# A change to a kernel

A Trainium2 kernel in Tile. Each change is traced through the code before it is run; then its result is given, and at the end why.

## The inputs

From the reference program:

~~~python
D_MODEL = 1024
BATCH = 1
SEQ = 1024
DEPTH = 1
CONV_WIDTH = D_MODEL
CONV_K = 3
N_Q_HEADS = 16
N_KV_HEADS = 4
HEAD_DIM = 64
ATTN_WIDTH = N_Q_HEADS * HEAD_DIM
KV_WIDTH = N_KV_HEADS * HEAD_DIM
WINDOW = 128
BLOCK = 128
N_BRANCHES = 2
EPS = 1e-6
NEG_INF = -1e30
IN_SIZES = (CONV_WIDTH, CONV_WIDTH, CONV_WIDTH, CONV_WIDTH,
            ATTN_WIDTH, KV_WIDTH, KV_WIDTH, ATTN_WIDTH,
            N_BRANCHES * D_MODEL)
IN_COLS = sum(IN_SIZES)
SPLIT_POINTS = tuple(int(c) for c in np.cumsum(IN_SIZES)[:-1])
N_MEM = 256
MIX_WIDTH = D_MODEL
POOL_WIDTH = MIX_WIDTH // 2
POOL_GROUPS = 4
POOL_GROUP_DIM = POOL_WIDTH // POOL_GROUPS
POOL_WINDOWS = (2, 4, 8, 16)
GLA_VALUE_WIDTH = MIX_WIDTH - POOL_WIDTH
GLA_KEY_WIDTH = GLA_VALUE_WIDTH // 2
GLA_HEADS = 4
GLA_DK = GLA_KEY_WIDTH // GLA_HEADS
GLA_DV = GLA_VALUE_WIDTH // GLA_HEADS
GLA_GATE_RANK = 16
GLA_GATE_NORMALIZER = 16.0
GLA_CHUNK = 64
OFF_Q = POOL_WIDTH
OFF_K = OFF_Q + GLA_KEY_WIDTH
XATTN_HEADS = 4
def setup_inputs(seed=0):
    out = dict(first_inputs(seed))
    for name, value in second_inputs(seed + 1).items():
        if name != "x":
            out[name + "_2"] = value
    return out
def setup_inputs(seed=0):
    import zlib
    import numpy as np
    out = dict(_drawn_inputs(seed))
    spreads = {}
    factors = {'q_norm_g': 8.0,
     'k_norm_g': 8.0,
     'sinks': 25.643,
     'gate_b': 8.0,
     'gk_b_2': 3.309,
     'gla_norm_w_2': 3.01,
     'norm_xattn_w_2': 8.0,
     'norm_mem_w_2': 7.201,
     'ffn_conv_b_2': 46.766,
     'norm_ffn_w_2': 8.0}
    for name, (base, spread) in spreads.items():
        noise = np.random.default_rng([zlib.crc32(name.encode()), seed]).standard_normal(out[name].shape)
        drawn = base * np.exp(spread * noise) if base else spread * noise
        out[name] = __import__('jax').numpy.asarray(drawn.astype(out[name].dtype))
    for name, factor in factors.items():
        out[name] = (out[name] * factor).astype(out[name].dtype)
    return out
~~~

## The kernel

This version passes the check below. Parts that the changes do not touch are left out, as marked.

~~~python
import numpy as np
from contextlib import ExitStack
import concourse.bass as bass
import concourse.tile as tile
from concourse import mybir
F32 = mybir.dt.float32
F32R = mybir.dt.float32r
U8 = mybir.dt.uint8
AF = mybir.ActivationFunctionType
ALU = mybir.AluOpType
AX = mybir.AxisListType
P = 128
D = 1024
NT = 1024
HT = 512
KT = 8
EPS = 1e-6
DFF = 2816
NFF = DFF // P
FF_GROUPS = ((0, 7), (7, 14), (14, 18), (18, 22))
POOL_WINDOWS = (2, 4, 8, 16)
VEC = {}
def _vec_layout():
    n = 0
    for name, w in (
        ("norm_g", 8), ("gate_b", 16), ("conv_w", 24), ("q_norm_g", 1), ("k_norm_g", 1),
        ("norm_mix", 8), ("pool_scale", 4), ("gk_b", 2), ("gla_norm", 1),
        ("norm_x", 8), ("norm_mem", 8), ("norm_ffn", 8),
        ("ffn_w", 132), ("ffn_b", 44), ("norm_fin", 8), ("sinks", 16),
    ):
        VEC[name] = n
        n += w
    VEC["_n"] = n
_vec_layout()
def _page_names():
# ... lines 36 to 45 left out
    names += [("wo", m) for m in range(KT)]
    names += [("glow",)]
    for p in range(2):
        names += [("q2", p), ("k2", p), ("v2", p, 0), ("v2", p, 1)]
    names += [("r2", i) for i in range(4)]
    names += [("p2", i) for i in range(4)]
# ... lines 52 to 61 left out
PAGES = _page_names()
PAGE = {n: i for i, n in enumerate(PAGES)}
def _stream():
    st = [("v", 0), ("v", 1)]
# ... lines 66 to 74 left out
    st += [("wo", m) for m in range(KT)] * 2
    st += [("glow",), ("p2", 0)]
    for p in range(2):
        st += [("q2", p), ("k2", p), ("v2", p, 0), ("v2", p, 1)]
    st += [("r2", 0), ("r2", 1), ("p2", 1), ("p2", 2), ("r2", 2), ("p2", 3), ("r2", 3)]
    st += [("wo2", m) for m in range(KT)] * 2
# ... lines 81 to 84 left out
    for g, (a, b) in enumerate(FF_GROUPS):
        for f in range(a, b):
            st += [("fg", f), ("fv", f)]
            if f == a and g in (1, 2):
                st += [("fd", g - 1, m) for m in range(KT)]
    st += [("fd", 2, m) for m in range(KT)]
    st += [("fd", 3, m) for m in range(KT)]
    return st
PAGE_COLS = {"glow": 128}
def build(tc, wp, vec, xT, memT, gk2, pw, cst, out, dbg=None):
    nc = tc.nc
    es = ExitStack()
    with es:
        _body(es, tc, nc, wp, vec, xT, memT, gk2, pw, cst, out, dbg)
def _body(es, tc, nc, wp, vec, xT, memT, gk2, pw, cst, out, dbg):
    cpool = es.enter_context(tc.tile_pool(name="cpool", bufs=1))
    wpool = es.enter_context(tc.tile_pool(name="wpool", bufs=2))
    hpool = es.enter_context(tc.tile_pool(name="hpool", bufs=64))
    gpool = es.enter_context(tc.tile_pool(name="gpool", bufs=8))
    tpool = es.enter_context(tc.tile_pool(name="tpool", bufs=8))
    spool = es.enter_context(tc.tile_pool(name="spool", bufs=4))
    psum = es.enter_context(tc.tile_pool(name="psum", bufs=1, space=bass.MemoryType.PSUM))
    es.enter_context(tc.manual_schedule())
    V, S, G, T = nc.vector, nc.scalar, nc.gpsimd, nc.tensor
    cnt = [0]
    def nm(s):
        cnt[0] += 1
        return f"{s}_{cnt[0]}"
    def hp(s, dt=F32, shape=(P, HT)):
        return hpool.tile(list(shape), dt, name=nm(s), tag="hp")
    def tp(s, dt=F32, shape=(P, HT)):
        return tpool.tile(list(shape), dt, name=nm(s), tag="tp")
    def pg(s, dt=F32, shape=(P, NT)):
        return gpool.tile(list(shape), dt, name=nm(s), tag="pg")
    def sm(s, shape, bufs=4):
        return spool.tile(list(shape), F32, name=nm(s), tag=s, bufs=bufs)
    def ps(tag, shape=(P, HT)):
        return psum.tile(list(shape), F32, name=nm("ps" + tag), tag=tag,
                         bufs={"mm": 3, "s": 2, "t": 2, "o": 1}[tag])
    def f(ap):
        return ap.bitcast(F32)
    def dump(name, ap):
        if dbg is not None and name in dbg:
            nc.sync.dma_start(dbg[name], ap)
    side = []
    def tick():
        W.flush()
        for g in list(side):
            if next(g, StopIteration) is StopIteration:
                side.remove(g)
    def drain():
        while side:
            tick()
    ident = cpool.tile([P, P], F32, name="ident")
    blk2 = cpool.tile([P, 2, 32], F32, name="blk2")
    mC = cpool.tile([P, P], F32, name="mC")
    ones = mC[:, 64:128]
    iC = cpool.tile([P, 2, P], U8, name="iC")
    rcnt = cpool.tile([P, 4, 16], F32, name="rcnt")
    vt = cpool.tile([P, VEC["_n"]], F32, name="vt")
    gkw = cpool.tile([16, 256], F32, name="gkw")
    nsink = cpool.tile([P, 16], F32, name="nsink")
    mhalf = cpool.tile([P, 8], F32, name="mhalf")
    def col(name, i=0, n=1):
        c = VEC[name] + i
        return vt[:, c:c + n]
    class Page:
        def __init__(self, his, los):
            self.his, self.los, self.n = his, los, 1024 // len(his)
        def __call__(self, c, n):
            i, c = c // self.n, c % self.n
            return self.his[i][:, c:c + n], self.los[i][:, c:c + n]
    class Weights:
        def __init__(self):
            self.names = _stream()
            self.raw, self.cut = {}, {}
            self.late = []
            self.nd = self.ns = self.ng = 0
        def dma(self):
            if self.nd < len(self.names):
                name = self.names[self.nd]
                n = ncols(name)
                raw = wpool.tile([P, 1024], F32, name=nm("wr"), tag="wr")
                nc.sync.dma_start(raw[:, :n], wp[PAGE[name], :, :n])
                self.raw[self.nd] = raw
                self.nd += 1
        def pf(self, spare=False):
            if self.ns < len(self.names):
                if self.ns >= self.nd:
                    self.dma()
                n = ncols(self.names[self.ns])
                raw = self.raw.pop(self.ns)
                if spare:
                    his = [hp("wsh", F32R) for _ in range(n // HT)]
                    los = [hp("wsl", F32R) for _ in range(n // HT)]
                    for i in range(n // HT):
                        c = slice(i * HT, (i + 1) * HT)
                        S.copy(his[i], raw[:, c])
                        self.late.append((los[i], raw[:, c], his[i]))
                else:
                    hi = wpool.tile([P, 1024], F32R, name=nm("wh"), tag="wh")
                    S.copy(hi[:, :n], raw[:, :n])
                    lo = wpool.tile([P, 1024], F32R, name=nm("wl"), tag="wl")
                    self.late.append((lo[:, :n], raw[:, :n], hi[:, :n]))
                    his, los = [hi], [lo]
                self.cut[self.ns] = Page(his, los)
                self.ns += 1
                while self.nd < min(self.ns + 2, len(self.names)):
                    self.dma()
        def flush(self):
            for lo, raw, hi in self.late:
                V.tensor_tensor(lo, raw, f(hi), ALU.subtract)
            self.late = []
        def get(self, name, pf=True, deep=False):
            assert self.names[self.ng] == name, (self.names[self.ng], name)
            if self.ns == self.ng:
                self.pf()
            self.flush()
            while pf and self.ns <= self.ng + (2 if deep else 1):
                self.pf(spare=deep and self.ns % 2 == 1)
            w = self.cut.pop(self.ng)
            self.ng += 1
            return w
    W = Weights()
    def ncols(name):
        if name[0] == "fd":
            a, b = FF_GROUPS[name[1]]
            return (b - a) * P
        return PAGE_COLS.get(name[0], 1024)
    def split(src, s, lo_in=None, eng=V):
        hi, lo = hp(s + "h", F32R), (lo_in or hp)(s + "l", F32R)
        S.copy(hi, src)
        eng.tensor_tensor(lo, src, f(hi), ALU.subtract)
        return hi, lo
    def mm3(out_ap, lh, ll, rh, rl, first, last):
        T.matmul(out_ap, lh, rh, start=first, stop=False)
        T.matmul(out_ap, lh, rl, start=False, stop=False)
        T.matmul(out_ap, ll, rh, start=False, stop=last)
    def dense(w, act, h, n=HT, msz=P, mid=None):
        o = ps("mm", (P, n))
        k = len(act)
        for kt in range(k):
            ah, al = act[kt][h]
            mm3(o[:msz], *w(kt * msz, msz), ah, al, kt == 0, kt == k - 1)
            if kt == k // 2 - 1:
                tick()
                if mid is not None:
                    mid()
        return o
    def both(name, act, evac):
        w = W.get(name)
        for h in range(2):
            evac(dense(w, act, h), h)
            tick()
    def first_two(na, nb, act, ea, eb):
        a = W.get(na)
        ea(dense(a, act, 0), 0)
        tick()
        b = W.get(nb, pf=False)
        eb(dense(b, act, 0), 0)
        tick()
# ... lines 246 to 251 left out
    def tokmajor(w, act, width, evac, halves=(0, 1)):
        for h in halves:
            for t2 in range(2):
                os_ = [ps("mm", (P, width)) for _ in range(2)]
                for half in range(2):
                    for i in range(2):
                        tk = slice((t2 * 2 + i) * P, (t2 * 2 + i + 1) * P)
                        for k in range(4):
                            kt = half * 4 + k
                            ah, al = act[kt][h]
                            mm3(os_[i], ah[:, tk], al[:, tk], *w[half](k * width, width), kt == 0, kt == KT - 1)
                        if half == 1:
                            evac(os_[i], h, t2 * 2 + i)
                    tick()
                    if half == 0 and t2 == 1 and h == 1:
                        W.pf()
    class Norm:
        def __init__(self):
            self.acc = None
        def add(self, x, eng=V):
            sq = tp("sq")[:, :x.shape[-1]]
            S.activation(sq, x, AF.Square)
            if self.acc is None:
                self.acc = sq
            else:
                eng.tensor_tensor(self.acc, self.acc, sq, ALU.add)
    def rstd_cols(sqs, nt, width, tag="t"):
        st = ps(tag, (P, 4, 64))
        for i, sq in enumerate(sqs):
            for t in range(nt):
                T.matmul(st[:, t, :], sq[:, t * P:(t + 1) * P], ones, start=i + t == 0, stop=i == len(sqs) - 1,
                         skip_group_check=True)
        ms = sm("ms", (P, 8))
        V.tensor_scalar(ms[:, :nt], st[:, :nt, 63], 1.0 / width, EPS, ALU.mult, ALU.add)
        rs = sm("rs", (P, 8))
        G.tensor_tensor(rs[:, :nt], ms[:, :nt], mhalf[:, :nt], ALU.pow)
        return rs
    def bcast_cols(rs, nt, tag="t"):
        R = ps(tag)
        for t in range(nt):
            T.matmul(R[:, t * P:(t + 1) * P], rs[:, t:t + 1].to_broadcast([P, P]), ident, start=True, stop=True)
        return R
    class Splits:
        def __init__(self, pool=False):
            self.due, self.n, self.pool = None, 0, pool
        def add(self, src, dst, s, lo_in=None):
            hi, lo = hp(s + "h", F32R), (lo_in or hp)(s + "l", F32R)
            S.copy(hi, src)
            dst[0], dst[1] = hi, lo
            self.flush()
            self.due = (lo, src, hi)
        def flush(self):
            if self.due is not None:
                lo, src, hi = self.due
                eng = G if self.pool and self.n % 2 else V
                eng.tensor_tensor(lo, src, f(hi), ALU.subtract)
                self.n += 1
                self.due = None
    def norm_thread(sqs, src, gname, h, nxt, fast, wait=1):
# ... lines 311 to 316 left out
        R = bcast_cols(rs, 4)
        sp = Splits(pool=fast)
        for kt in range(KT):
# ... lines 320 to 329 left out
    def grid(n):
        return [[None, None] for _ in range(n)]
    xs = grid(KT)
    def load_x(h, kt, eng=nc.sync):
        xs[kt][h] = hp("x")
        eng.dma_start(xs[kt][h], xT[kt, :, h * HT:(h + 1) * HT])
# ... lines 336 to 347 left out
    for kt in range(KT):
        load_x(1, kt)
    nc.gpsimd.dma_start(mC, cst[:, 128:256])
    nc.gpsimd.dma_start(ident, cst[:, 0:128])
    G.memset(mhalf, -0.5)
    G.memset(blk2, 0.0)
# ... lines 354 to 358 left out
    def raw_split(kt, h):
        x, g = xs[kt][h], col("norm_g", kt)
        hi, lo = hp("xrh", F32R), hp("xrl", F32R)
        S.activation(hi, x, AF.Copy, scale=g)
        V.scalar_tensor_tensor(lo, x, g, f(hi), ALU.mult, ALU.subtract)
        nrms[h].add(x, V if h and kt % 2 else G)
        hR[kt][h] = (hi, lo)
    def k_split(i):
        for p in range(2):
            wk[p].append(split(wkr[p, i], "wk"))
    def x_thread(h):
        rx[h] = rstd_cols([nrms[h].acc], 4, D, "o")
        for _ in range(3):
            yield
        R = bcast_cols(rx[h], 4, "s")
        yield
        sp = Splits(pool=True)
        for kt in range(KT):
            t = tp("xn")
            V.scalar_tensor_tensor(t, xs[kt][h], col("norm_g", kt), R, ALU.mult, ALU.mult)
            hT[kt][h] = [None, None]
            sp.add(t, hT[kt][h], "xn")
            if kt % 2:
                yield
        sp.flush()
    kp = [(pg("kh", F32R), pg("kl", F32R)) for _ in range(2)]
    wk = [[], []]
    def k_mm(o, p, kt, h):
        wh, wl = wk[p][kt // 4]
        c = slice(kt % 4 * P, kt % 4 * P + P)
        mm3(o, wh[:, c], wl[:, c], *hR[kt][h], kt == 0, kt == KT - 1)
    def k_dense(h):
        os_ = [ps("mm") for _ in range(2)]
        if h == 0:
            for kt in range(KT):
                for p in range(2):
                    k_mm(os_[p], p, kt, h)
            for p in range(2):
                k_evac(os_[p], p, h)
        else:
            for p in range(2):
                for kt in range(KT):
                    k_mm(os_[p], p, kt, h)
                    if kt == 3:
                        tick()
                k_evac(os_[p], p, h)
                tick()
    def k_evac(o, p, h):
        kh, kl = kp[p]
        sq = tp("ksq")
        S.activation(sq, o, AF.Square)
        kg = tp("kg")
        V.tensor_scalar(kg, o, col("k_norm_g"), None, ALU.mult)
        def thread():
            yield
            if p:
                yield
            st = ps("t", (P, 4, 64))
            for t in range(4):
                T.matmul(st[:, t, :], sq[:, t * P:(t + 1) * P], blk2.rearrange("p a b -> p (a b)"), start=True, stop=True)
            yield
            ms, r2 = sm("ms", (P, 8)), sm("r2", (P, 4))
            V.scalar_tensor_tensor(r2, rx[h][:, :4], 1.0 / 64, rx[h][:, :4], ALU.mult, ALU.mult)
            V.tensor_tensor(ms.rearrange("p (a b) -> p a b", b=2), st[:, :, 0:64:32],
                            r2[:, :, None].to_broadcast([P, 4, 2]), ALU.mult)
            V.tensor_scalar(ms, ms, EPS, None, ALU.add)
            rs = sm("rs", (P, 8))
            G.tensor_tensor(rs, ms, mhalf, ALU.pow)
            G.tensor_tensor(rs.rearrange("p (a b) -> p a b", b=2), rs.rearrange("p (a b) -> p a b", b=2),
                            rx[h][:, :4, None].to_broadcast([P, 4, 2]), ALU.mult)
            yield
            rb = tp("rb")
            V.tensor_copy(rb.rearrange("p (a b) -> p a b", b=64), rs[:, :, None].to_broadcast([P, 8, 64]))
            yield
            yield
            R = ps("t")
            for t in range(4):
                T.matmul(R[:, t * P:(t + 1) * P], rb[:, t * P:(t + 1) * P], ident, start=True, stop=True)
            yield
            V.tensor_tensor(kg, kg, R, ALU.mult)
            sl = slice(h * HT, (h + 1) * HT)
            S.copy(kh[:, sl], kg)
            V.tensor_tensor(kl[:, sl], kg, f(kh[:, sl]), ALU.subtract)
        side.insert(0, thread())
    vv = [(pg("vh", F32R, (P, 4, 256)), pg("vl", F32R, (P, 4, 256))) for _ in range(2)]
    def v_evac(o, h, t):
        vh, vl = vv[h]
        r = rx[h][:, t:t + 1]
        S.activation(vh[:, t, :], o, AF.Copy, scale=r)
        V.scalar_tensor_tensor(vl[:, t, :], o, r, f(vh[:, t, :]), ALU.mult, ALU.subtract)
    def second_half():
        for kt in range(KT):
            raw_split(kt, 1)
            if kt % 2:
                yield
        yield
        yield
        yield from x_thread(1)
    k_split(0)
    for kt in range(4):
        raw_split(kt, 0)
    k_split(1)
    for kt in range(4, KT):
        raw_split(kt, 0)
    wv = [W.get(("v", 0)), W.get(("v", 1), pf=False)]
    nc.gpsimd.dma_start(rcnt, cst[:, 386:450].rearrange("p (a b) -> p a b", a=4))
    iCf = tp("iCf", shape=(P, 2, P))
    nc.gpsimd.dma_start(iCf, cst[:, 450:706].rearrange("p (a b) -> p a b", a=2))
    nc.gpsimd.dma_start(gkw, gk2)
    k_dense(0)
    side.append(second_half())
    side.append(x_thread(0))
    tokmajor(wv, hR, 256, v_evac, (0,))
    k_dense(1)
    V.tensor_copy(iC, iCf)
    V.tensor_scalar(nsink, col("sinks", 0, 16), -1.0, None, ALU.mult)
    tokmajor(wv, hR, 256, v_evac, (1,))
    oT = [[[None, None] for _ in range(4)] for _ in range(2)]
    def z_evac(p, j):
        def run(o, h):
            t = hp("o")
            S.activation(t, o, AF.Silu)
            oT[p][j][h] = t
        return run
    for p in range(2):
        for j in range(4):
            if (p, j) == (0, 0):
                first_two(("z", 0, 0), ("z", 0, 1), hT, z_evac(0, 0), z_evac(0, 1))
            elif (p, j) != (0, 1):
                both(("z", p, j), hT, z_evac(p, j))
    qT = {}
    rqt = {}
    def q_group(p, h):
        rq = spool.tile([P, 4, 4, 2], F32, name=nm("rq"), tag="rq", bufs=3)
        rqt[p, h] = rq
        for j in range(4):
            w = W.get(("q", p, j), pf=False)
            o = dense(w, hT, h, mid=W.pf)
            tick()
            sq = tp("qsq")
            S.activation(sq, o, AF.Square)
            qh, ql = hp("qh", F32R), hp("ql", F32R)
            S.activation(qh, o, AF.Copy, scale=col("q_norm_g"))
            V.scalar_tensor_tensor(ql, o, col("q_norm_g"), f(qh), ALU.mult, ALU.subtract)
            qT[p, j, h] = (qh, ql)
            def stats(sq=sq, j=j):
                st = ps("t", (P, 4, 64))
                for t in range(4):
                    T.matmul(st[:, t, :], sq[:, t * P:(t + 1) * P], blk2.rearrange("p a b -> p (a b)"), start=True, stop=True)
                ms = sm("ms", (P, 8))
                V.tensor_scalar(ms.rearrange("p (a b) -> p a b", b=2), st[:, :, 0:64:32], 1.0, 64 * EPS, ALU.mult, ALU.add)
                G.tensor_tensor(rq[:, :, j, :], ms.rearrange("p (a b) -> p a b", b=2),
                                mhalf.rearrange("p (a b) -> p a b", b=2), ALU.pow)
                return
                yield
            side.append(stats())
    class Unit:
        def __init__(self, p, h, b, par):
            self.p, self.h, self.b, self.par = p, h, b, par
            self.n = 4 * h + b
            self.rows = slice(par * 64, par * 64 + 64)
            self.qc = slice(b * P, (b + 1) * P)
        def scores(self):
            p, n, h, par = self.p, self.n, self.h, self.par
            kh, kl = kp[p]
            rows, qc = self.rows, self.qc
            pr = tp("pr", shape=(P, 4, P))
            c0 = 0 if n else P
            kc = slice((n - 1) * P + c0, (n + 1) * P)
            if n == 0:
                G.memset(pr, -1e30)
            for half in range(2):
                s = ps("s", (P, 2, 256))
                for jj in range(2):
                    qh, ql = qT[p, half * 2 + jj, h]
                    mm3(s[:, jj, c0:], qh[rows, qc], ql[rows, qc], kh[rows, kc], kl[rows, kc], True, True)
                hs = slice(2 * half, 2 * half + 2)
                if n:
                    S.copy(pr[:, hs, :], s[:, :, 0:P])
                V.copy_predicated(pr[:, hs, :], iC[:, 0:1, :].to_broadcast([P, 2, P]), s[:, :, P:])
            rq = rqt[p, h]
            g = 2 * p + par
            mx = sm("mx", (P, 4))
            V.tensor_reduce(mx, pr, axis=AX.X, op=ALU.max, negate=True)
            V.tensor_tensor(mx, mx, rq[:, self.b, :, par], ALU.mult)
            nmx = sm("nmx", (P, 4))
            V.tensor_tensor(nmx, mx, nsink[:, g * 4:g * 4 + 4], ALU.min)
            sd = sm("sd", (P, 4))
            V.tensor_tensor(sd, nmx, col("sinks", g * 4, 4), ALU.add)
            self.pr, self.nmx, self.sd = pr, nmx, sd
        def expo(self):
            S.activation(self.sd, self.sd, AF.Exp)
            den = sm("den", (P, 4))
            rq = rqt[self.p, self.h]
            for j in range(4):
                S.activation(self.pr[:, j, :], self.pr[:, j, :], AF.Exp, bias=self.nmx[:, j:j + 1],
                             scale=rq[:, self.b, j, self.par:self.par + 1], accum_out=den[:, j:j + 1])
            self.den = den
        def finish(self):
            pr, den = self.pr, self.den
            V.tensor_tensor(den, den, self.sd, ALU.add)
            V.reciprocal(den, den)
            V.tensor_tensor(pr, pr, den[:, :, None].to_broadcast([P, 4, P]), ALU.mult)
        def turn(self):
            pt = ps("t", (P, 4, P))
            for j in range(4):
                T.transpose(pt[:, j, :], self.pr[:, j, :], ident)
            ch, cl = tp("pch", F32R, (P, 4, P)), tp("pcl", F32R, (P, 4, P))
            S.copy(ch, pt)
            V.tensor_tensor(cl, pt, f(ch), ALU.subtract)
            ops = []
            p, n = self.p, self.n
            vc = slice(p * P, (p + 1) * P)
            if n:
                ph, pl = tp("pph", F32R, (P, 4, P)), tp("ppl", F32R, (P, 4, P))
# ... lines 574 to 585 left out
        def values(self):
            o = ps("o")
            k = len(self.ops)
            for i, (a0, a1, b0, b1) in enumerate(self.ops):
                mm3(o, a0, a1, b0.rearrange("p a b -> p (a b)"), b1.rearrange("p a b -> p (a b)"), i == 0, i == k - 1)
            for j in range(4):
                t = oT[self.p][j][self.h]
                V.tensor_tensor(t[self.rows, self.qc], t[self.rows, self.qc], o[self.rows, j * P:(j + 1) * P], ALU.mult)
    osp = grid(KT)
    def attention():
# ... lines 596 to 599 left out
        for i in range(n + 3):
# ... lines 601 to 608 left out
            if i < n:
                units[i].scores()
            if i >= n - 6 and todo:
                j, h = todo.pop(0)
                osp[j][h] = split(oT[0][j][h], "o")
# ... lines 614 to 627 left out
    def gb_evac(m, fn):
        t = pg("mg")
        mg.append(t)
        def run(o, h):
            S.activation(t[:, h * HT:(h + 1) * HT], o, fn, bias=col("gate_b", 8 + m))
        return run
    for m in range(4):
# ... lines 635 to 638 left out
    def ao_evac(m):
        def run(o, h):
            sl = slice(h * HT, (h + 1) * HT)
            V.tensor_tensor(mg[m][:, sl], mg[m][:, sl], o, ALU.mult)
        return run
# ... lines 644 to 650 left out
    for c in range(KT):
        cs, accs, prev = [], [], []
        w0, w1, w2 = (col("conv_w", k * 8 + c) for k in range(3))
        def cc_evac(o, h):
            t = tp("cc")
            S.copy(t, o)
            cs.append(t)
        def cv_evac(o, h):
            cv = tp("cvp", shape=(P, HT + 2))
            if h == 0:
                G.memset(cv[:, 0:2], 0.0)
# ... lines 662 to 670 left out
        def cz_evac(o, h):
            t = tp("csz")
            S.activation(t, o, AF.Silu)
            V.tensor_tensor(accs[h], accs[h], t, ALU.mult)
        def cb_evac(o, h):
            V.tensor_tensor(accs[h], accs[h], o, ALU.mult)
            yc[c][h] = split(accs[h], "yc")
# ... lines 678 to 683 left out
    def mg_split(m, h):
        mgs[m][h] = split(mg[m][:, h * HT:(h + 1) * HT], "mg")
    def mg_thread(h, n):
        for m in range(n):
            mg_split(m, h)
            if m % 2:
                yield
    for m in range(KT):
        sg = []
        def ga_evac(o, h):
            t = tp("ga")
            S.activation(t, o, AF.Sigmoid, bias=col("gate_b", m))
            sg.append(t)
        def co_evac(o, h):
            sl = slice(h * HT, (h + 1) * HT)
            V.tensor_tensor(sg[h], sg[h], o, ALU.mult)
            V.tensor_tensor(mg[m][:, sl], mg[m][:, sl], sg[h], ALU.add)
            if m == KT - 1 and h == 0:
                mg_split(m, h)
        both(("ga", m), hT, ga_evac)
        if m == KT - 1:
            side.append(mg_thread(0, m))
            for h in range(2):
                for kt in range(KT):
                    load_x(h, kt, nc.gpsimd)
        both(("co", m), yc, co_evac)
    side.append(mg_thread(1, KT))
    dump("mg", mg[0])
    def residual(wname, act, gname, nxt, fast=True):
        for h in range(2):
            nrm = Norm()
            for m in range(KT):
                w = W.get((wname, m))
                o = dense(w, act, h)
                V.tensor_tensor(xs[m][h], xs[m][h], o, ALU.add)
                nrm.add(xs[m][h], V if m == KT - 1 else G)
                tick()
            side.append(norm_thread([nrm.acc], xs, gname, h, nxt, fast and h == 1, 1 + (h and not fast)))
    xn = grid(KT)
    residual("wo", mgs, "norm_mix", xn)
    gl = [None, None]
    def glow_evac(o, h):
        t = hp("gl")
        S.copy(t[:16], o[:16])
        gl[h] = t
    pwc = [None]
    cat = grid(KT)
    def p_evac(i):
        win = POOL_WINDOWS[i]
        ph_, pl_ = pg("poh", F32R), pg("pol", F32R)
        hist = []
        c = slice(i * P, (i + 1) * P)
        pr_ = sm("pwr", (P, P), 1)
        nc.gpsimd.dma_start(pr_, pw[:, c])
        ph = spool.tile([P, P], F32R, name=nm("pwh"), tag="pwh", bufs=1)
        S.copy(ph, pr_)
        pl = spool.tile([P, P], F32R, name=nm("pwl"), tag="pwl", bufs=1)
        V.tensor_tensor(pl, pr_, f(ph), ALU.subtract)
        def run(o, h):
            pt = tp("pt", shape=(P, HT + 16))
            if h == 0:
                G.memset(pt[:, 0:16], 0.0)
            else:
                V.tensor_copy(pt[:, 0:16], hist[0][:, HT:HT + 16])
            S.copy(pt[:, 16:], o)
            hist.append(pt)
            src, d = pt, 1
            while d < win:
                nx = tp("pw", shape=(P, HT + 16))
                V.tensor_tensor(nx[:, 2 * d - 1:], src[:, 2 * d - 1:], src[:, d - 1:HT + 16 - d], ALU.add)
                src, d = nx, 2 * d
            s = tp("pd")
            V.scalar_tensor_tensor(s, src[:, 16:], 1.0 / win, pt[:, 16:], ALU.mult, ALU.subtract)
            if h == 0:
                t16 = sm("t16", (P, 16), 1)
                V.tensor_tensor(t16[:, :win], src[:, 16:16 + win], rcnt[:, i, :win], ALU.mult)
                V.tensor_tensor(s[:, :win], t16[:, :win], pt[:, 16:16 + win], ALU.subtract)
            hi, lo = tp("pdh", F32R), tp("pdl", F32R)
            S.copy(hi, s)
            V.tensor_tensor(lo, s, f(hi), ALU.subtract)
            def mix():
                for _ in range(3):
                    yield
                o = ps("t")
                mm3(o, ph, pl, hi, lo, True, True)
                sl = slice(h * HT, (h + 1) * HT)
                S.activation(ph_[:, sl], o, AF.Copy, scale=col("pool_scale", i))
                V.scalar_tensor_tensor(pl_[:, sl], o, col("pool_scale", i), f(ph_[:, sl]), ALU.mult, ALU.subtract)
                cat[i][h] = (ph_[:, sl], pl_[:, sl])
            side.append(mix())
        return run
    def glow_dense(a, h):
        o = ps("mm")
        for kt in range(KT):
            ah, al = xn[kt][h]
            mm3(o[:16], *a(kt * 16, 16), ah, al, kt == 0, kt == KT - 1)
            if kt == 3:
                tick()
        return o
    gates = {}
    def gate_chain(p, h, wait=1):
        for _ in range(wait):
            yield
        z = ps("t")
        T.matmul(z, gkw[:, p * P:(p + 1) * P], gl[h][:16], start=True, stop=True)
        a, b = tp("ga"), tp("gb")
        S.activation(a, z, AF.Abs, bias=col("gk_b", p))
        V.tensor_scalar(b, z, col("gk_b", p), 0.0, ALU.add, ALU.min)
        yield
        S.activation(a, a, AF.Exp, scale=-1.0)
        S.activation(a, a, AF.Ln, bias=1.0)
        yield
        V.tensor_tensor(b, b, a, ALU.subtract)
        for c in range(8):
            cs_ = slice(c * 64, (c + 1) * 64)
            V.tensor_tensor_scan(a[:, cs_], b[:, cs_], b[:, cs_], 0.0, ALU.add, ALU.bypass)
        e1, e2, e3 = hp("e1"), hp("e2"), hp("e3")
        g3 = a.rearrange("p (c t) -> p c t", t=64)
        V.tensor_tensor(e3.rearrange("p (c t) -> p c t", t=64), g3[:, :, 63:64].to_broadcast([P, 8, 64]), g3,
                        ALU.subtract)
        yield
        S.activation(e1, a, AF.Exp, scale=1.0 / 16)
        S.activation(e2, a, AF.Exp, scale=-1.0 / 16)
        dc = sm("dc", (P, 8), 4)
        S.activation(dc, g3[:, :, 63], AF.Exp, scale=1.0 / 16)
        S.activation(e3, e3, AF.Exp, scale=1.0 / 16)
        gates[p, h] = (e1, e2, e3, dc)
    a = W.get(("glow",))
    glow_evac(glow_dense(a, 0), 0)
    side.append(gate_chain(0, 0))
    tick()
    b = W.get(("p2", 0), pf=False)
    pe = p_evac(0)
    pe(dense(b, xn, 0), 0)
    tick()
    o = glow_dense(a, 1)
    W.pf()
    glow_evac(o, 1)
    side.append(gate_chain(0, 1, 2))
    tick()
    pe(dense(b, xn, 1), 1)
    tick()
    v2 = {}
    gla = grid(4)
    def gla_project(p, first=False):
        def q_evac(o, h):
            e1 = gates[p, h][0]
            V.scalar_tensor_tensor(e1, o, 0.125, e1, ALU.mult, ALU.mult)
        def k_evac2(o, h):
            e2, e3 = gates[p, h][1:3]
            V.tensor_tensor(e3, o, e3, ALU.mult)
            V.tensor_tensor(e2, o, e2, ALU.mult)
            def turn():
                yield
                tt = ps("t", (P, 4, P))
                for t in range(4):
                    T.transpose(tt[:, t, :], e3[:, t * P:(t + 1) * P], ident)
                S.copy(e3.rearrange("p (a b) -> p a b", a=4), tt)
            side.append(turn())
        both(("q2", p), xn, q_evac)
        both(("k2", p), xn, k_evac2)
        if first:
            side.append(gate_chain(1, 0))
            side.append(gate_chain(1, 1, 2))
        v2[p] = [pg("v2", shape=(P, 4, 256)) for _ in range(2)]
        def v_evac2(o, h, t):
            S.copy(v2[p][h][:, t, :], o)
        tokmajor([W.get(("v2", p, 0)), W.get(("v2", p, 1), pf=False)], xn, 256, v_evac2)
    def gla_thread(p):
        st = [pg("st", shape=(P, 8, P)) for _ in range(2)]
        G.memset(st[0][:, 0, :], 0.0)
        for c in range(15):
            h, t, r0 = c // 8, (c % 8) // 2, (c % 2) * 64
            o = ps("s", (P, 256))
            T.matmul(o, gates[p, h][2][r0:r0 + 64, t * P:(t + 1) * P], v2[p][h][r0:r0 + 64, t, :], start=True, stop=True)
            h1, c1 = (c + 1) // 8, (c + 1) % 8
            dc = gates[p, h][3]
            for a in range(2):
                rw = slice(a * 64, a * 64 + 64)
                V.scalar_tensor_tensor(st[h1][rw, c1, :], st[h][rw, c % 8, :], dc[rw, c % 8:c % 8 + 1],
                                       o[rw, a * P:(a + 1) * P], ALU.mult, ALU.add)
            if c % 2:
                yield
        def unit(h, a):
            rw = slice(a * 64, a * 64 + 64)
            qd, kd = gates[p, h][:2]
            s = ps("t", (P, 4, P))
            for t in range(4):
                tk = slice(t * P, (t + 1) * P)
                T.matmul(s[:, t, :], kd[rw, tk], qd[rw, tk], start=True, stop=True)
            sc = tp("sc", shape=(P, 4, P))
            G.memset(sc, 0.0)
            V.copy_predicated(sc, iC[:, 1:2, :].to_broadcast([P, 4, P]), s)
            yield
            o = ps("o")
            for t in range(4):
                T.matmul(o[:, t * P:(t + 1) * P], v2[p][h][:, t, a * P:(a + 1) * P], sc[:, t, :], start=True, stop=False,
                         skip_group_check=True)
                for cc in range(2):
                    c = 2 * t + cc
                    if h == 0 and c == 0:
                        continue
                    T.matmul(o[:, c * 64:(c + 1) * 64], st[h][rw, c, :], qd[rw, c * 64:(c + 1) * 64],
                             start=False, stop=cc == 1, skip_group_check=True)
            sq = tp("osq")
            S.activation(sq, o, AF.Square)
            og = hp("og")
            V.tensor_scalar(og, o, col("gla_norm"), None, ALU.mult)
            yield
            rs = rstd_cols([sq], 4, P)
            yield
            yield
            R = bcast_cols(rs, 4)
            V.tensor_tensor(og, og, R, ALU.mult)
            gla[2 * p + a][h] = og
        live = []
        for h in range(2):
            for a in range(2):
                live.append(unit(h, a))
                for g in list(live):
                    if next(g, StopIteration) is StopIteration:
                        live.remove(g)
                yield
        while live:
            for g in list(live):
                if next(g, StopIteration) is StopIteration:
                    live.remove(g)
            yield
    def r_evac(i):
        def run(o, h):
            t = tp("sr")
            S.activation(t, o, AF.Silu)
            V.tensor_tensor(gla[i][h], gla[i][h], t, ALU.mult)
            cat[4 + i][h] = split(gla[i][h], "gla", tp if i == 3 else None)
        return run
    gla_project(0, True)
    side.append(gla_thread(0))
    gla_project(1)
    drain()
    side.append(gla_thread(1))
    both(("r2", 0), xn, r_evac(0))
    both(("r2", 1), xn, r_evac(1))
    both(("p2", 1), xn, p_evac(1))
    drain()
    both(("p2", 2), xn, p_evac(2))
    both(("r2", 2), xn, r_evac(2))
    both(("p2", 3), xn, p_evac(3))
    both(("r2", 3), xn, r_evac(3))
    drain()
    dump("gla", gla[0][0])
    order = [4, 5, 6, 7, 0, 1, 2, 3]
    act = [cat[i] for i in order]
    mem = []
    def mem_thread():
        ml = []
        for i in range(4):
            t = tp("mem", shape=(P, 2, 256))
            nc.gpsimd.dma_start(t, memT[2 * i:2 * i + 2].rearrange("k p t -> p k t"))
            ml.append(t)
        yield
        yield
        st = ps("t", (P, 4, 64))
        for i in range(4):
            sq = tp("msq", shape=(P, 2, 256))
            S.activation(sq, ml[i], AF.Square)
            yield
            for k in range(2):
                for t in range(2):
                    T.matmul(st[:, t, :], sq[:, k, t * P:(t + 1) * P], ones, start=i + k + t == 0, stop=i == 3 and k == 1,
                             skip_group_check=True)
        ms = sm("ms", (P, 8))
        V.tensor_scalar(ms[:, :2], st[:, :2, 63], 1.0 / D, EPS, ALU.mult, ALU.add)
# ... lines 956 to 958 left out
        R = bcast_cols(rs, 2)
        for i in range(4):
            for k in range(2):
                V.scalar_tensor_tensor(ml[i][:, k, :], ml[i][:, k, :], col("norm_mem", 2 * i + k), R[:, :256],
                                       ALU.mult, ALU.mult)
            hi, lo = split(ml[i].rearrange("p a b -> p (a b)"), "mem")
            for k in range(2):
                c = slice(k * 256, (k + 1) * 256)
                mem.append([(hi[:, c], lo[:, c])])
            yield
    xn = grid(KT)
    side.append(mem_thread())
    residual("wo2", act, "norm_x", xn, False)
    km = []
    kmt = [(pg("kmh", F32R, (P, 4, 256)), pg("kml", F32R, (P, 4, 256))) for _ in range(2)]
    for m in range(KT):
        w = W.get(("mk", m), deep=True)
        o = dense(w, mem, 0, 256)
        kh, kl = kmt[m // 4]
        S.copy(kh[:, m % 4, :], o)
        V.tensor_tensor(kl[:, m % 4, :], o, f(kh[:, m % 4, :]), ALU.subtract)
        km.append((kh[:, m % 4, :], kl[:, m % 4, :]))
        tick()
    vm = [(pg("vmh", F32R), pg("vml", F32R)) for _ in range(2)]
    for c in range(2):
        os_ = [ps("s" if c else "mm") for _ in range(2)]
        for i in range(4):
            w = W.get(("mv", c, i), deep=4 * c + i < 6)
            for k in range(2):
                kt = 2 * i + k
                ah, al = mem[kt][0]
                for t in range(2):
                    tk = slice(t * P, (t + 1) * P)
                    mm3(os_[t], ah[:, tk], al[:, tk], *w(k * HT, HT), kt == 0, kt == KT - 1)
            tick()
        for t in range(2):
            sl = slice(c * HT, (c + 1) * HT)
            S.copy(vm[t][0][:, sl], os_[t])
            V.tensor_tensor(vm[t][1][:, sl], os_[t], f(vm[t][0][:, sl]), ALU.subtract)
    drain()
    ox = grid(KT)
    def xattn(h, q):
        def soft(hd, t2):
            s = ps("s", (P, 2, 256))
            for tt in range(2):
                tk = slice((2 * t2 + tt) * P, (2 * t2 + tt + 1) * P)
                for k in range(2):
                    qh, ql = q[2 * hd + k]
                    kh, kl = km[2 * hd + k]
                    mm3(s[:, tt, :], qh[:, tk], ql[:, tk], kh, kl, k == 0, k == 1)
            mx = sm("mx", (P, 4))
            V.tensor_reduce(mx[:, :2], s, axis=AX.X, op=ALU.max)
            nmx = sm("nmx", (P, 4))
            V.tensor_scalar(nmx[:, :2], mx[:, :2], -1.0 / 16, None, ALU.mult)
            pr = tp("xp", shape=(P, 2, 256))
            den = sm("den", (P, 4))
            for tt in range(2):
# ... lines 1016 to 1018 left out
        def norm(pr, den):
            V.reciprocal(den[:, :2], den[:, :2])
            V.tensor_tensor(pr, pr, den[:, :2, None].to_broadcast([P, 2, 256]), ALU.mult)
        def turn(pr, t2, pth, ptl):
            pt = ps("t", (P, 2, 2, P))
            for tt in range(2):
                for mt in range(2):
                    T.transpose(pt[:, mt, tt, :], pr[:, tt, mt * P:(mt + 1) * P], ident)
            for mt in range(2):
                c = slice(t2 * 256, (t2 + 1) * 256)
                src = pt[:, mt].rearrange("p a b -> p (a b)")
                S.copy(pth[mt][:, c], src)
                V.tensor_tensor(ptl[mt][:, c], src, f(pth[mt][:, c]), ALU.subtract)
        def values(hd, pth, ptl):
            for k in range(2):
                o = ps("s" if k else "o")
                dc = slice((2 * hd + k) * P, (2 * hd + k + 1) * P)
                for mt in range(2):
                    mm3(o, vm[mt][0][:, dc], vm[mt][1][:, dc], pth[mt], ptl[mt], mt == 0, mt == 1)
                oh, ol = hp("oxh", F32R), hp("oxl", F32R)
                S.copy(oh, o)
                V.tensor_tensor(ol, o, f(oh), ALU.subtract)
                ox[2 * hd + k][h] = (oh, ol)
# ... lines 1042 to 1055 left out
    def xq(h):
        q = []
        for m in range(KT):
            w = W.get(("xq", m))
            o = dense(w, xn, h)
            qh, ql = hp("xqh", F32R), hp("xql", F32R)
            S.copy(qh, o)
            V.tensor_tensor(ql, o, f(qh), ALU.subtract)
            q.append((qh, ql))
            tick()
        return q
# ... lines 1067 to 1105 left out
    def down(g, halves, norms=None):
        act = [acts[ft][1:] for ft in range(*FF_GROUPS[g])]
        for m in range(KT):
            w = W.get(("fd", g, m))
            for h in halves:
                o = dense(w, act, h)
                V.tensor_tensor(xs[m][h], xs[m][h], o, ALU.add)
                if norms is not None:
                    norms.add(xs[m][h])
                tick()
# ... lines 1116 to 1125 left out
    def final(sqs, h, c, n, last):
# ... lines 1127 to 1133 left out
        R = bcast_cols(rs, n // P)
# ... lines 1135 to 1165 left out
def _layout(inp):
    A = lambda n: np.ascontiguousarray(np.asarray(inp[n]))
    w = {}
    def tiles(W, n):
        K = W.shape[0]
        return W[:, n * P:(n + 1) * P].reshape(K // P, P, P).transpose(1, 0, 2).reshape(P, -1)
    w_in = A("w_in")[0]
    c0 = 0
# ... lines 1174 to 1190 left out
    def put(name, a):
        pages[PAGE[name], :, :a.shape[1]] = a
    def rows(W, k0, nk):
        return W[k0 * P:(k0 + nk) * P].reshape(nk, P, -1).transpose(1, 0, 2).reshape(P, -1)
# ... lines 1195 to 1242 left out
    def cols(a):
        return np.asarray(a).reshape(-1, P).T
    vec = np.concatenate([
        cols(A("norm_g")), cols(A("gate_b")), cols(A("conv_w")),
        np.tile(A("q_norm_g")[0], 2)[:, None], np.tile(A("k_norm_g")[0], 2)[:, None],
# ... lines 1248 to 1270 left out
def kernel(**inputs):
# ... lines 1272 to 1277 left out
    for name, a in _layout(inputs).items():
        arrays[f"in_{name}_dram"] = a
        args.append(nc.dram_tensor(f"in_{name}_dram", a.shape, _mybir.dt.from_np(a.dtype), kind="ExternalInput").ap())
    args.append(nc.dram_tensor("out_0_dram", (KT, P, NT), F32, kind="ExternalOutput").ap())
# ... lines 1282 to 1287 left out
~~~

## The check

Each version is built for the chip and then run in the instruction-level simulator with its race detector on. The run must end, and the outputs must be finite and agree with the reference within bounds. A version can fail by a data race, a semaphore race, a deadlock, NaN or inf, wrong values, a read of memory that it has not written, or a refusal by the build. The simulator fills memory that was never written with NaN and refuses most reads of bytes that still belong to an earlier tile. Tile gives a tile its slot at its first write; tiles of one tag take their slots in the order in which the code first writes them, while other ready work may be reordered; a deadlock over slots is found when the kernel is built. The race detector takes semaphore waits and drains, with what follows from them, as order. Queue order serves between TensorE's matmuls and transposes, except in the row-tile case below; on another engine it does not order a compute instruction's write after an earlier compute instruction's read, whatever the distance. It also counts as data races, when nothing orders them, two engines on one PSUM bank and 32-partition quadrant, reads included; two matmuls from different row tiles of one tiling mode into one bank and quadrant; and two Pool instructions in which different Q7 cores both read or both write the same 16 partitions, the cores being counted from each operand's start partition. A wait on an engine's compute instruction covers its earlier compute instructions. Most reads of SBUF or PSUM bytes last written under another tensor's name are refused, padding included.

## Change 1, to the kernel above

~~~diff
--- before.py
+++ after.py
@@ -142,7 +142,7 @@
     iC = cpool.tile([P, 2, P], U8, name="iC")
     rcnt = cpool.tile([P, 4, 16], F32, name="rcnt")
     vt = cpool.tile([P, VEC["_n"]], F32, name="vt")
-    gkw = cpool.tile([16, 256], F32, name="gkw")
+    gkw = cpool.tile([32, 256], F32, name="gkw")
     nsink = cpool.tile([P, 16], F32, name="nsink")
     mhalf = cpool.tile([P, 8], F32, name="mhalf")
     def col(name, i=0, n=1):
@@ -464,7 +464,8 @@
     nc.gpsimd.dma_start(rcnt, cst[:, 386:450].rearrange("p (a b) -> p a b", a=4))
     iCf = tp("iCf", shape=(P, 2, P))
     nc.gpsimd.dma_start(iCf, cst[:, 450:706].rearrange("p (a b) -> p a b", a=2))
-    nc.gpsimd.dma_start(gkw, gk2)
+    for i in range(2):
+        nc.gpsimd.dma_start(gkw[16 * i:16 * i + 16], gk2)
     k_dense(0)
     side.append(second_half())
     side.append(x_thread(0))
@@ -724,7 +725,7 @@
     gl = [None, None]
     def glow_evac(o, h):
         t = hp("gl")
-        S.copy(t[:16], o[:16])
+        S.copy(t[:32], o[:32])
         gl[h] = t
     pwc = [None]
     cat = grid(KT)
@@ -772,11 +773,20 @@
                 cat[i][h] = (ph_[:, sl], pl_[:, sl])
             side.append(mix())
         return run
-    def glow_dense(a, h):
+    gw = [None]
+    def glow_weights():
+        w = W.get(("glow",))
+        t = tp("gw", F32R, (P, KT, 32))
+        hi, lo = (x.rearrange("p (k c) -> p k c", c=16) for x in w(0, KT * 16))
+        S.copy(t[:, :, 0:16], f(hi))
+        V.tensor_copy(t[:, :, 16:32], f(lo))
+        gw[0] = t
+    def glow_dense(h):
         o = ps("mm")
         for kt in range(KT):
             ah, al = xn[kt][h]
-            mm3(o[:16], *a(kt * 16, 16), ah, al, kt == 0, kt == KT - 1)
+            T.matmul(o[:32], gw[0][:, kt, :], ah, start=kt == 0, stop=False, skip_group_check=True)
+            T.matmul(o[:16], gw[0][:, kt, 0:16], al, start=False, stop=kt == KT - 1, skip_group_check=True)
             if kt == 3:
                 tick()
         return o
@@ -785,7 +795,7 @@
         for _ in range(wait):
             yield
         z = ps("t")
-        T.matmul(z, gkw[:, p * P:(p + 1) * P], gl[h][:16], start=True, stop=True)
+        T.matmul(z, gkw[:, p * P:(p + 1) * P], gl[h][:32], start=True, stop=True)
         a, b = tp("ga"), tp("gb")
         S.activation(a, z, AF.Abs, bias=col("gk_b", p))
         V.tensor_scalar(b, z, col("gk_b", p), 0.0, ALU.add, ALU.min)
@@ -808,15 +818,15 @@
         S.activation(dc, g3[:, :, 63], AF.Exp, scale=1.0 / 16)
         S.activation(e3, e3, AF.Exp, scale=1.0 / 16)
         gates[p, h] = (e1, e2, e3, dc)
-    a = W.get(("glow",))
-    glow_evac(glow_dense(a, 0), 0)
+    glow_weights()
+    glow_evac(glow_dense(0), 0)
     side.append(gate_chain(0, 0))
     tick()
     b = W.get(("p2", 0), pf=False)
     pe = p_evac(0)
     pe(dense(b, xn, 0), 0)
     tick()
-    o = glow_dense(a, 1)
+    o = glow_dense(1)
     W.pf()
     glow_evac(o, 1)
     side.append(gate_chain(0, 1, 2))
@@ -864,38 +874,49 @@
                                        o[rw, a * P:(a + 1) * P], ALU.mult, ALU.add)
             if c % 2:
                 yield
-        def unit(h, a):
-            rw = slice(a * 64, a * 64 + 64)
+        def unit(h, b):
             qd, kd = gates[p, h][:2]
-            s = ps("t", (P, 4, P))
-            for t in range(4):
-                tk = slice(t * P, (t + 1) * P)
-                T.matmul(s[:, t, :], kd[rw, tk], qd[rw, tk], start=True, stop=True)
-            sc = tp("sc", shape=(P, 4, P))
+            c0 = 4 * b
+            qz = tp("qz", shape=(P, 4, 2, 64))
+            G.memset(qz, 0.0)
+            for a in range(2):
+                rw = slice(a * 64, a * 64 + 64)
+                G.tensor_copy(qz[rw, :, a, :], qd[rw, b * 256:(b + 1) * 256].rearrange("p (c t) -> p c t", t=64))
+            s = ps("t", (P, 2, 2, P))
+            for a in range(2):
+                rw = slice(a * 64, a * 64 + 64)
+                for t in range(2):
+                    tk = slice((2 * b + t) * P, (2 * b + t + 1) * P)
+                    T.matmul(s[:, a, t, :], kd[rw, tk], qd[rw, tk], start=True, stop=True)
+            sc = tp("sc", shape=(P, 2, 2, P))
             G.memset(sc, 0.0)
-            V.copy_predicated(sc, iC[:, 1:2, :].to_broadcast([P, 4, P]), s)
-            yield
-            o = ps("o")
-            for t in range(4):
-                T.matmul(o[:, t * P:(t + 1) * P], v2[p][h][:, t, a * P:(a + 1) * P], sc[:, t, :], start=True, stop=False,
-                         skip_group_check=True)
+            V.copy_predicated(sc.rearrange("p a b c -> p (a b) c"), iC[:, 1:2, :].to_broadcast([P, 4, P]),
+                              s.rearrange("p a b c -> p (a b) c"))
+            yield
+            o = ps("o", (P, 2, 256))
+            for t in range(2):
+                for a in range(2):
+                    T.matmul(o[:, a, t * P:(t + 1) * P], v2[p][h][:, 2 * b + t, a * P:(a + 1) * P], sc[:, a, t, :],
+                             start=a == 0, stop=False, skip_group_check=True)
                 for cc in range(2):
                     c = 2 * t + cc
-                    if h == 0 and c == 0:
+                    if h == 0 and c0 + c == 0:
                         continue
-                    T.matmul(o[:, c * 64:(c + 1) * 64], st[h][rw, c, :], qd[rw, c * 64:(c + 1) * 64],
+                    T.matmul(o[:, :, c * 64:(c + 1) * 64], st[h][:, c0 + c, :], qz[:, c].rearrange("p a t -> p (a t)"),
                              start=False, stop=cc == 1, skip_group_check=True)
-            sq = tp("osq")
-            S.activation(sq, o, AF.Square)
-            og = hp("og")
+            sq, og = tp("osq"), tp("og", shape=(P, 2, 256))
+            S.activation(sq, o.rearrange("p a t -> p (a t)"), AF.Square)
             V.tensor_scalar(og, o, col("gla_norm"), None, ALU.mult)
             yield
             rs = rstd_cols([sq], 4, P)
             yield
             yield
             R = bcast_cols(rs, 4)
-            V.tensor_tensor(og, og, R, ALU.mult)
-            gla[2 * p + a][h] = og
+            for a in range(2):
+                if b == 0:
+                    gla[2 * p + a][h] = hp("gla")
+                V.tensor_tensor(gla[2 * p + a][h][:, b * 256:(b + 1) * 256], og[:, a], R[:, a * 256:(a + 1) * 256],
+                                ALU.mult)
         live = []
         for h in range(2):
             for a in range(2):
~~~

### Trace

1. The hunks in order.
- `gkw` grows from [16, 256] to [32, 256] in cpool. Its single DMA becomes two, to partitions 0-15 and 16-31.
- `glow_evac` copies 32 rows of `o` instead of 16.
- `glow_weights` adds a tp tile `gw` of (P, 8, 32) F32R, written by S and V. `glow_dense` issues two matmuls per kt instead of three.
- `gate_chain` contracts over 32 rows.
- The call sites drop the page handle.
- `unit(h, a)` becomes `unit(h, b)`: new tp tile `qz`, `s` as (P, 2, 2, P) on tag t, `sc` in the same shape, `o` as (P, 2, 256), state matmuls over 128 rows, `og` moved from hp to tp, and `gla` tiles written in two halves.

2. gkw. Loop i=0 writes `gkw[0:16]`, i=1 writes `gkw[16:32]`, both from `gk2` of 16 rows. All 32 rows are written under that name before `T.matmul(z, gkw[...], gl[h][:32])`. Growth is zero, since a small tile reserves its bytes on every partition anyway. This closes.

3. The glow weights. Is the rearrangement right? The old call was `a(kt * 16, 16)`, so columns 16kt to 16kt+15 belong to kt. `w(0, KT * 16)` with `"p (k c) -> p k c", c=16` gives the same blocks. At kt=0 these are columns 0-15, at kt=3 48-63, at kt=7 112-127, all inside the 128 columns of the page. `W.get` flushes `late` before returning, so `lo` has been issued. S writes columns 0:16 of each block and V writes 16:32; together they cover `gw`. Both sources are already F32R values, so the second rounding changes nothing.

4. The glow product. The first matmul puts hi·ah in rows 0-15 and lo·ah in rows 16-31. The second adds hi·al to rows 0-15. At kt=0, `start=True` covers bank × quadrant 0, and `o[:16]` with start=False then accumulates on set bits. Rows 16-31 receive no further write except the 32-row matmuls. At kt=7 the stop falls on `o[:16]` only, but the Trainium skill's PSUM page says last_mm has no observable effect. Both matmuls use K=128, hence one row tile. `gkw` holds gk2 twice, so z = gk2ᵀ·(rows 0-15 + rows 16-31), the old three terms. The values hold.

5. tp pressure: does `gw`, held until `glow_dense(1)`, exhaust 8 slots? In `run(o, 0)` of `p_evac(0)` the live tiles are ga, gb, gw, pt, s, hi, lo, which is 7; `pw` is dead by then. A pending split tile of `norm_thread` may make 8. In the next tick s is dead, and two xn tiles, if still live, would again give 8. That fits as far as it is visible; part of `norm_thread` is left out, so the margin is thin and not fully provable. Strict rotation is not what happens, since `hist[0]` with i=3 already outlives eight tp tiles.

6. Unit, first trip, p=0, h=0, b=0. c0=0. `G.memset(qz, 0.0)` covers the tile, then G copies `qd[0:64, 0:256]` to `qz[0:64, :, 0, :]` and `qd[64:128, 0:256]` to `qz[64:128, :, 1, :]`. Both operands are SBUF, legal for Pool. The result is block-diagonal per chunk. The memset and the copies overlap, so a dependency exists there.

7. The scores of the same trip:
`s = ps("t", (P, 2, 2, P))` is 2·2·128·4 = 2048 bytes, exactly one bank on 128 partitions.
The loop issues, in order:
- a=0, t=0: `kd[0:64, 0:128]`, `qd[0:64, 0:128]` into `s[:, 0, 0, :]`, bytes 0-511.
- a=0, t=1: rows 0:64 into bytes 512-1023.
- a=1, t=0: `kd[64:128, 0:128]`, `qd[64:128, 0:128]` into bytes 1024-1535.
- a=1, t=1: rows 64:128 into bytes 1536-2047.
Is that still one row tile? No. The operands start at partition 0 for a=0 and at 64 for a=1, with K=64 each, so these are two row tiles of the 64-row mode. All four outputs have M=128 and touch all four quadrants of the one bank. In the old unit `rw` was fixed for the whole of `s`, so each bank saw only one row tile.

8. Does anything order a=0, t=1 before a=1, t=0? They stand next to each other on TensorE; no instruction of another engine lies between that the second must wait for. The columns are disjoint, so there is no byte dependency. Queue order serves TensorE instructions except across row tiles of one tiling mode into one bank and quadrant. The Trainium skill's PSUM page says two TensorE writes from different row tiles of one mode into one bank × quadrant raise the collision error, disjoint columns or not mattering only for which error appears. The framework's bank tracking gives two TensorE instructions queue order only and names row tiles as the exception. The pair is therefore an unordered PSUM conflict. It recurs for b=1 (tk 256:384 and 384:512), for h=1 and for p=1.

9. Values matmuls. `o` is (P, 2, 256), again one bank. The sc matmuls use K=128. The state matmul takes `st[h][:, c0 + c, :]` and `qz[:, c]` as 128 columns (a, t), K=128 too, into `o[:, :, c*64:(c+1)*64]`, with a outer and t inner, matching. The row-tile mixture is absent here. Flags: at t=0 a=0 has start=True, clearing the bank; a=1 has start=False on clear bits and overwrites. At t=1, start=True clears bits again, but the t=0 columns are finished, and columns 128:256 of a=1 are overwritten on clear bits. For h=0, b=0, c=0 the state term is skipped rightly. The arithmetic is sound.

10. Pool neighbours. `G.tensor_copy(qz[64:128, ...])` has core 0 on partitions 64-79, and the next Pool instruction, `G.memset(sc, 0.0)`, has core 4 writing partitions 64-79. No byte is shared. By the check's Pool rule that is a second suspect of the same kind, if the build adds no wait.

11. The tail. `rstd_cols([sq], 4, P)` yields four blocks (a, t) of 128 columns; R has columns a·256 + t·128, matching `R[:, a * 256:(a + 1) * 256]`. `gla[2 * p + a][h]` is allocated at b=0 and its other half written at b=1. The unit for b=0 is appended first, so it reaches this point first. `drain()` finishes both before `r_evac` for p=0 and for p=1. Values close.

12. Weighing. The glow half and the arithmetic of the unit hold. The score matmuls of steps 7 and 8 are met on every schedule, in the first unit, with adjacent issue. The Pool pair is possible besides and is the same class; the tp margin is weaker evidence. The forecast is a data race reported on the PSUM bank of `s`.

Verdict before the run: it fails with a data race (chance of passing: 4 in 100).

### Result

The version deadlocked.

~~~text
DeadlockException: Deadlock detected!
Tile wr_1756_10438 (needed by I-10439, InstDMACopy from kernel.py::168) is waiting for a slot of tag 'wr' of pool 'wpool' (bufs=2); all of that tag's slots are held by wr_1664_10060, wr_1690_10178.
Tile sc_1723_10324 (needed by I-10325, InstMemset from kernel.py::892) is waiting for a slot of tag 'tp' of pool 'tpool' (bufs=8); all of that tag's slots are held by og_1694_10203, og_1710_10265, og_1720_10312, osq_1719_10311, pdh_1703_10242, pdl_1704_10243, pt_1698_10230, qz_1721_10315.
Tile pst_1733_10361 (needed by I-10362, InstMatmult from kernel.py::282) is waiting for a slot of tag 't' of pool 'psum' (bufs=2); all of that tag's slots are held by pst_1722_10319, pst_1730_10352.
If the tiles on a line above must be live at the same time, raise bufs= for their tag or give some of them another tag.
  line 1303, in kernel: with _tile.TileContext(nc) as tc:
~~~

## Trying a fix

Tag tp has eight slots. In the fourth round of gla_thread, sc_1723 is the ninth: og_1694, og_1710 and og_1720 belong to the first three units, osq_1719 to the third, qz_1721 to the fourth, and pt_1698, pdh_1703, pdl_1704 to p_evac(1). Each og waits for bcast_cols three rounds later, behind sc in the order of first writes. The line that moved og from hp to tp set this off; wr_1756 and pst_1733 only wait behind it. A repair must return og to hp, since qz is needed. Steps 7, 8 and 10 name a hidden race and a suspect: scores mixing row tiles in one bank, and Pool copies starting at partition 64 before memset(sc). Block-diagonal qz gives 128-row scores, and Vector takes the copies.

~~~diff
--- before.py
+++ after.py
@@ -882,11 +882,11 @@
             for a in range(2):
                 rw = slice(a * 64, a * 64 + 64)
-                G.tensor_copy(qz[rw, :, a, :], qd[rw, b * 256:(b + 1) * 256].rearrange("p (c t) -> p c t", t=64))
+                V.tensor_copy(qz[rw, :, a, :], qd[rw, b * 256:(b + 1) * 256].rearrange("p (c t) -> p c t", t=64))
             s = ps("t", (P, 2, 2, P))
-            for a in range(2):
-                rw = slice(a * 64, a * 64 + 64)
-                for t in range(2):
-                    tk = slice((2 * b + t) * P, (2 * b + t + 1) * P)
-                    T.matmul(s[:, a, t, :], kd[rw, tk], qd[rw, tk], start=True, stop=True)
+            for t in range(2):
+                tk = slice((2 * b + t) * P, (2 * b + t + 1) * P)
+                for cc in range(2):
+                    T.matmul(s[:, :, t, cc * 64:(cc + 1) * 64], kd[:, tk], qz[:, 2 * t + cc].rearrange("p a t -> p (a t)"),
+                             start=True, stop=True)
             sc = tp("sc", shape=(P, 2, 2, P))
             G.memset(sc, 0.0)
@@ -905,5 +905,5 @@
                     T.matmul(o[:, :, c * 64:(c + 1) * 64], st[h][:, c0 + c, :], qz[:, c].rearrange("p a t -> p (a t)"),
                              start=False, stop=cc == 1, skip_group_check=True)
-            sq, og = tp("osq"), tp("og", shape=(P, 2, 256))
+            sq, og = tp("osq"), hp("og", shape=(P, 2, 256))
             S.activation(sq, o.rearrange("p a t -> p (a t)"), AF.Square)
             V.tensor_scalar(og, o, col("gla_norm"), None, ALU.mult)
~~~

At sc_1723 tp now holds six tiles. The tightest later point, run(o, 1) of p_evac(1), counts exactly eight: osq, qz, sc, the first half's pdh and pdl, and pt with two pw tiles. In hp the count stays near 62 of 64. All score matmuls use 128 rows, zeros cancel the other head, and every column of s is written. No printed Pool compute starts at partition 64. The thin slot margins and left-out lines remain the main risk. Chance of passing: 79 in 100.

The patched version passed the check.

The run confirms that the patch cures the deadlock; it was not run on a chip. Neither the row-tile race nor the Pool suspect was reported, so moving the copies off Pool is unproven. It gives up `og` in tp. Corrections: "the fourth round of gla_thread" is the `live` loop's fourth. "A repair must return og to hp" is too strong: the message also offers more slots or another tag, though neither was tried. "behind sc in the order of first writes" fails: that order holds within one tag, and pst_1730, the first unit's `R`, already had its slot. The message shows that og_1694 was still held, but not what kept its last read waiting. The hp count guesses at left-out lines.

## Why change 1 failed

A tile keeps its slot until its last access, and first writes within one tag keep code order, so a first write that finds all `bufs` slots held by tiles whose last accesses wait behind it cannot get a slot. The check's text gives the slot at the first write and the order of first writes, and `tpool` has `bufs=8`. Before the change `og` lay in hp and `qz` did not exist, so overlapping units held only `sc` and `osq` in tp.

On a chip. The build stops while the instructions are being ordered, so no program exists and nothing reaches a chip.

The trace in hindsight. Step 1 recorded "`og` moved from hp to tp" beside the new `qz`, yet no later step counted tp slots in the unit. Step 5 counted them only for `gw`, reached 8 of 8, called the margin thin and stopped. Step 12 then dismissed the margin as weaker evidence and forecast a data race, but the build never produced a program in which one could be found. No step followed the `live` loop and its yields together with `both(("p2", 1), xn, p_evac(1))`.

Steps 7 and 8 named a second fault, two row tiles in the bank of `s`. It follows from the stated row-tile rule, but no run tested it, since the build stopped first. Step 8 is wrong that disjoint columns decide which error appears: by the PSUM page of the Trainium skill, the number of columns per matmul decides between a reported collision (four or more) and silently wrong sums (one or two). The patched version lacks it, as its score matmuls contract all 128 partitions with `qz`. Step 10's Pool pair remains a suspect only. The patched version puts the copies on `V`, so its pass does not show whether the build would have added a wait.

To carry over. When a change moves a tile that lives across yields into a shared tag, or adds one there, count that tag's live tiles with every overlapping generator and side thread at its furthest overlap. Do this even when a race has already been found.
